# A change to a kernel

A Trainium2 kernel in Tile for eight cores. Each change is traced through the code before it is run; then its result is given, and at the end why.

## The inputs

From the reference program:

~~~python
D_MODEL = 2048
BATCH = 1
SEQ = 256
DEPTH = 1
CHUNK = 64
N_MEM = 256
MIX_WIDTH = D_MODEL
CONV_CH = MIX_WIDTH // 2
CONV_WIDTH = 31
SGU_CH = MIX_WIDTH - CONV_CH
SGU_GROUPS = 8
SGU_GROUP_DIM = SGU_CH // SGU_GROUPS
GMLP_CHUNK = 128
XA_HEADS = 4
XA_HEAD_DIM = D_MODEL // XA_HEADS
D_FF = 5632
MACARON_SCALE = 0.5
RMS_EPS = 1e-6
LN_EPS = 1e-5
kernel_name = "hybrid_conformer_conv_gmlp_macaron"
_drawn_inputs = setup_float32
def setup_float32(seed: int = 0) -> dict:
    key = jax.random.key(0)
    ks = jax.random.split(key, 32)
    L, D, F = DEPTH, D_MODEL, D_FF
    def nrm(k, shape, fan_in):
        return jax.random.normal(k, shape, jnp.float32) * (fan_in ** -0.5)
    def gain(k, shape):
        return 1.0 + 0.05 * jax.random.normal(k, shape, jnp.float32)
    def bias(k, shape, s=0.02):
        return s * jax.random.normal(k, shape, jnp.float32)
    return {
        "x": jax.random.normal(ks[0], (BATCH, SEQ, D), jnp.float32),
        "mem": jax.random.normal(ks[1], (BATCH, N_MEM, D), jnp.float32),
        "ffn1_norm": gain(ks[2], (L, D)),
        "ffn1_w_in": nrm(ks[3], (L, D, 2 * F), D),
        "ffn1_w_out": nrm(ks[4], (L, F, D), F),
        "mix_norm": gain(ks[5], (L, D)),
        "w_mix_in": nrm(ks[6], (L, D, 2 * CONV_CH + 2 * SGU_CH), D),
        "conv_w": nrm(ks[7], (L, CONV_WIDTH, CONV_CH), CONV_WIDTH),
        "conv_b": bias(ks[8], (L, CONV_CH)),
        "conv_ln_g": gain(ks[9], (L, CONV_CH)),
        "conv_ln_b": bias(ks[10], (L, CONV_CH)),
        "sgu_ln_g": gain(ks[11], (L, SGU_CH)),
        "sgu_ln_b": bias(ks[12], (L, SGU_CH)),
        "sgu_w": nrm(ks[13], (L, SGU_GROUPS, GMLP_CHUNK, GMLP_CHUNK), GMLP_CHUNK),
        "sgu_b": 1.0 + 0.1 * jax.random.normal(ks[14], (L, SGU_GROUPS, GMLP_CHUNK), jnp.float32),
        "out_norm_conv": gain(ks[15], (L, CONV_CH)),
        "out_norm_sgu": gain(ks[16], (L, SGU_CH)),
        "w_mix_out": nrm(ks[17], (L, MIX_WIDTH, D), MIX_WIDTH),
        "xattn_norm": gain(ks[18], (L, D)),
        "mem_norm": gain(ks[19], (L, D)),
        "w_q": nrm(ks[20], (L, D, D), D),
        "w_kv": nrm(ks[21], (L, D, 2 * D), D),
        "w_o": nrm(ks[22], (L, D, D), D),
        "ffn2_norm": gain(ks[23], (L, D)),
        "ffn2_w_in": nrm(ks[24], (L, D, 2 * F), D),
        "ffn2_w_out": nrm(ks[25], (L, F, D), F),
        "final_norm": gain(ks[26], (D,)),
    }
def setup_float32(seed=0):
    import zlib
    import numpy as np
    out = dict(_drawn_inputs(seed))
    spreads = {}
    factors = {'conv_b': 2.772,
     'conv_ln_b': 5.714,
     'sgu_ln_g': 3.541,
     'sgu_ln_b': 8.0,
     'xattn_norm': 8.0,
     'mem_norm': 8.0,
     'ffn2_norm': 3.941}
    for name, (base, spread) in spreads.items():
        noise = np.random.default_rng([zlib.crc32(name.encode()), seed]).standard_normal(out[name].shape)
        drawn = base * np.exp(spread * noise) if base else spread * noise
        out[name] = __import__('jax').numpy.asarray(drawn.astype(out[name].dtype))
    for name, factor in factors.items():
        out[name] = (out[name] * factor).astype(out[name].dtype)
    return out
def setup_inputs():
    return {k: jnp.asarray(v).astype(jnp.bfloat16) for k, v in setup_float32(0).items()}
~~~

## The kernel

This version passes the check below. Parts that the changes do not touch are left out, as marked.

~~~python
from contextlib import ExitStack, contextmanager
import concourse.bass as bass
import concourse.tile as tile
from concourse import mybir
from concourse.masks import make_identity
BF = mybir.dt.bfloat16
H = mybir.dt.float16
F32 = mybir.dt.float32
I32 = mybir.dt.int32
ALU = mybir.AluOpType
ACTF = mybir.ActivationFunctionType
AX = mybir.AxisListType
GROUPS = [list(range(8))]
ALL8 = ("core_a", "core_b", "hbm")
D = 2048
KT = 16
# ... lines 17 to 19 left out
def input_shard_spec():
    v = (None, ALL8)
    return {
# ... lines 23 to 35 left out
        "sgu_b": (None, ALL8, None),
        "out_norm_conv": v,
        "out_norm_sgu": v,
        "w_mix_out": (None, None, ALL8),
        "w_q": (None, None, ("core_a", "core_b")),
# ... lines 41 to 48 stand in the diff
        lat, pe, tmin = next(g)
        live.append([max(lat, tmin), prio, pe, g])
    t = 0.0
    while live:
        now = [x for x in live if x[0] <= t + 0.05]
# ... lines 54 to 61 stand in the diff
        except StopIteration:
            live.remove(x)
def kernel(tc, ins, outs):
    nc = tc.nc
    V, A, G, T, S = nc.vector, nc.scalar, nc.gpsimd, nc.tensor, nc.sync
    ET = mybir.EngineType
    pid_s = S.partition_id()
    pid_v = V.partition_id()
    with ExitStack() as es:
        es.enter_context(nc.allow_non_contiguous_dma(reason="small vectors"))
        const = es.enter_context(tc.tile_pool(name="const", bufs=1))
        wpool = es.enter_context(tc.tile_pool(name="wpool", bufs=1))
        act = es.enter_context(tc.tile_pool(name="act", bufs=1))
        work = es.enter_context(tc.tile_pool(name="work", bufs=2))
        psA = es.enter_context(tc.tile_pool(name="psA", bufs=5, space=bass.MemoryType.PSUM))
        psB = es.enter_context(tc.tile_pool(name="psB", bufs=3, space=bass.MemoryType.PSUM))
# ... lines 78 to 92 stand in the diff
        S.dma_start(out=vec1[:], in_=ins["ffn1_norm"][0, :].rearrange("(k p) -> k p", p=128))
        xn_t = act.tile([128, 2, D], BF, name="xn", tag="natA")
        xn = [xn_t[:, 0, :], xn_t[:, 1, :]]
        load(xn[0], ins["x"][0, 0:128, :])
        idf = const.tile([128, 128], F32, name="idf")
        make_identity(nc, idf[:])
        idb = const.tile([128, 128], BF, name="idb")
        V.tensor_copy(out=idb[:], in_=idf[:])
        idh = const.tile([128, 128], H, name="idh")
        V.tensor_copy(out=idh[:], in_=idf[:])
        onesf = const.tile([128, 128], F32, name="onesf")
        V.memset(onesf[:], 1.0)
        onesb = const.tile([128, 128], BF, name="onesb")
# ... lines 106 to 108 left out
        vecs = const.tile([64, 128], BF, name="vecs")
        V.memset(vecs[:], 0.0)
        apad = const.tile([128, 30 + 256], H, name="apad")
        V.memset(apad[:, 0:30], 0.0)
        sel = const.tile([128, 64], F32, name="sel")
        V.tensor_copy(out=sel[:], in_=idf[:, bass.ds((pid_v % 2) * 64, 64)])
# ... lines 115 to 118 left out
        def ffn_loads(pre, w_in, w_out):
            wv = w_in[0].rearrange("(k p) f -> p k f", p=128)
            win, wout, todo = [], [], []
            def one_in(gu, c0, cn, off, kc):
                if len(win) <= kc:
                    win.append(wpool.tile([128, 8, 1408], BF, name=f"{pre}win{kc}", tag=f"win{kc}"))
                load(
                    win[kc][:, :, off : off + cn],
                    wv[:, kc * 8 : kc * 8 + 8, bass.ds(pid_s * FPC + (gu * 5632 + c0), cn)],
                )
            def one_out(k):
                kp = 128 if k < 5 else 64
                t = wpool.tile([128, D], BF, name=f"{pre}wout{k}", tag=f"wout{k}")
                if k == 5:
                    G.memset(t[64:128, :], 0.0)
                load(t[:kp, :], w_out[0, F0[k] : F0[k] + kp, :])
                wout.append(t)
            for (gu, c0, cn), off in zip(SEG, OFF):
                for kc in range(2):
                    todo.append(lambda gu=gu, c0=c0, cn=cn, off=off, kc=kc: one_in(gu, c0, cn, off, kc))
            for k in range(6):
                todo.append(lambda k=k: one_out(k))
            return win, wout, todo
        win1, wout1, todo = ffn_loads("f1", ins["ffn1_w_in"], ins["ffn1_w_out"])
        todo[0]()
        todo[1]()
        load(xn[1], ins["x"][0, 128:256, :])
# ... lines 146 to 148 left out
        for h in range(2):
            t = const.tile([128, 256], BF, name=f"xso{h}")
            S.dma_start(out=t[:], in_=ins["x"][0, h * 128 : (h + 1) * 128, bass.ds(pid_s * 256, 256)])
            xs_own.append(t)
        wmi = wpool.tile([128, KT, 4, 128], BF, name="wmi")
        wmiv = ins["w_mix_in"][0].rearrange("(k p) f -> p k f", p=128)
# ... lines 155 to 190 stand in the diff
            return vT[:, row[nm] + i : row[nm] + i + 1]
        def rpow(out, ss, scale, eps, n=1):
# ... lines 193 to 210 stand in the diff
            A.activation(jk[:], src, ACTF.Square, accum_out=ss[:])
            rpow(r, ss[:], 1.0 / D, RMS_EPS)
        ex, sem = {}, {}
        cur = [None]
        @contextmanager
        def phase(stream, bufs):
            for nm, (shape, tag) in bufs.items():
                ex[nm] = act.tile(shape, H, name=nm, tag=tag)
            with tc.collective(
                replica_groups=GROUPS, shared_outs=[ex[n][:] for n in bufs], sems=len(bufs), stream=stream
            ) as c:
# ... lines 222 to 235 stand in the diff
        def off_g(f):
            return f * 128 if f < 2 else 640 + (f - 2) * 128
        def off_u(f):
            return 256 + f * 128 if f < 2 else 1024 + (f - 2) * 128
        def new_hid():
            hid = work.tile([128, 6, 128], H, name="hid")
            V.memset(hid[64:128, 5, :], 0.0)
            return hid
        def hid_evac(hid, f, gp, up, Rb):
            n = 128 if f < 5 else 64
            g = work.tile([128, 128], F32, name="ff_g", tag="w512", bufs=8)
            V.tensor_tensor(g[:n, :], gp, Rb[:n, :], ALU.mult)
            u = work.tile([128, 128], F32, name="ff_u", tag="w512", bufs=8)
            V.tensor_tensor(u[:n, :], up, Rb[:n, :], ALU.mult)
            th = work.tile([128, 128], F32, name="ff_th", tag="w512", bufs=8)
            A.activation(th[:n, :], g[:n, :], ACTF.Tanh, scale=0.5)
            V.tensor_tensor(u[:n, :], g[:n, :], u[:n, :], ALU.mult)
            V.scalar_tensor_tensor(hid[:n, f, :], th[:n, :], 1.0, u[:n, :], ALU.add, ALU.mult)
        def ffn_tile(win, xk, Rb, hid, f):
            ps = psA.tile([128, 2, 128], F32, name="ffps", tag="a")
            if f < 5:
                in_mm(win, xk, ps[:, 0, :], off_g(f))
                in_mm(win, xk, ps[:, 1, :], off_u(f))
                hid_evac(hid, f, ps[:, 0, :], ps[:, 1, :], Rb)
            else:
                in_mm(win, xk, ps[:, 0, :], 512)
                hid_evac(hid, f, ps[64:128, 0, :], ps[0:64, 0, :], Rb)
        def out_T(wout, hid, send, q):
            ps = psA.tile([128, 4, 128], F32, name="fops", tag="a")
            for c in range(4):
# ... lines 266 to 277 stand in the diff
            V.tensor_tensor(t1[:], r[:, 0:4, :], r[:, 4:8, :], ALU.add)
            t2 = work.tile([128, 2, 256], H, name="s8b", tag="w1k", bufs=5)
            V.tensor_tensor(t2[:], t1[:, 0:2, :], t1[:, 2:4, :], ALU.add)
            t3 = work.tile([128, 256], F32, name="s8c", tag="w1k", bufs=5)
            V.tensor_tensor(t3[:], t2[:, 0, :], t2[:, 1, :], ALU.add)
            return t3
        def x_pay(x, gname):
            pay = work.tile([128, 258], H, name="xpay", tag="pay", bufs=3)
            sq = work.tile([128, 2, 128], BF, name="xsq", tag="w512", bufs=8)
            A.activation(sq[:], x[:], ACTF.Square)
            for c in range(2):
                V.tensor_scalar(pay[:, c * 128 : c * 128 + 128], x[:, c, :], gcol(gname, c), None, ALU.mult)
            return pay, sq
        def x_send(pay, sq, nm):
# ... lines 292 to 299 stand in the diff
            V.tensor_reduce(out=st[:], in_=v, axis=AX.X, op=ALU.add)
            return st
        def bcast_rows(cols, n):
            dg = work.tile([128, 2, 128], F32, name="bdg", tag="w1k", bufs=5)
            for i in range(n):
                V.tensor_scalar(dg[:, i, :], idf[:], cols[:, i : i + 1], None, ALU.mult)
            ps = psB.tile([128, 2, 128], F32, name="bps", tag="s")
            T.matmul(ps[:, 0:n, :], onesf[:], dg[:, 0:n, :], start=True, stop=True)
            return ps
        def recv_x(nm):
            st = recv_stat(nm, 256, 1)
            r = work.tile([128, 1], F32, name="rx")
            rpow(r[:], st[:], 1.0 / D, RMS_EPS)
            e = ex[nm]
# ... lines 314 to 316 left out
        def rb_of(r):
            ps = bcast_rows(r, 1)
            Rb = work.tile([128, 128], F32, name="Rb")
            A.copy(Rb[:], ps[:, 0, :])
            return Rb
        x1, x2, x3, x3n, Rx, hid1, xres = {}, {}, {}, {}, {}, {}, {}
        xT = act.tile([128, KT, 256], H, name="xT", tag="xT")
        g1T = const.tile([128, 16], F32, name="g1T")
        gch = const.tile([128, 1], F32, name="gch")
        diag = const.tile([128, 31, 128], BF, name="diag")
# ... lines 327 to 333 stand in the diff
            r0 = 0
            for nm, src, n in [
                ("mem", ins["mem_norm"][0, :], 16),
                ("mix", ins["mix_norm"][0, :], 2),
                ("xattn", ins["xattn_norm"][0, :], 2),
                ("ffn2", ins["ffn2_norm"][0, :], 2),
                ("gconv", ins["out_norm_conv"][0, :], 1),
                ("gsgu", ins["out_norm_sgu"][0, :], 1),
            ]:
                G.dma_start(out=vecs[r0 : r0 + n, :], in_=src.rearrange("(k p) -> k p", p=128))
                row[nm] = r0
                r0 += n
            G.dma_start(out=vecs[r0 : r0 + 31, :], in_=ins["conv_w"][0, :, :])
            row["convw"] = r0
            def bload(nm, src, n):
                t = const.tile([128, n], BF, name=nm)
                G.dma_start(out=t[:], in_=src.partition_broadcast(128))
                w[nm] = t
            w["sw"] = const.tile([128, 128], BF, name="sw")
            G.dma_start(out=w["sw"][:], in_=ins["sgu_w"][0, 0, :, :])
            for nm, src in [("cb", ins["conv_b"][:, :]), ("sb", ins["sgu_b"][0, :, :])]:
                w[nm] = const.tile([128, 128], BF, name=nm)
                G.memset(w[nm][:], 0.0)
                G.dma_start(out=w[nm][0:1, :], in_=src)
            bload("clg", ins["conv_ln_g"][0, :], 128)
            bload("clb", ins["conv_ln_b"][0, :], 128)
            bload("slg", ins["sgu_ln_g"][0, :], 128)
            bload("slb", ins["sgu_ln_b"][0, :], 128)
            bload("gfin", ins["final_norm"][:], 256)
# ... lines 363 to 371 left out
        def residuals():
            for h in range(2):
                pt = psB.tile([128, 2, 128], BF, name="xrp", tag="s")
# ... lines 375 to 382 left out
        def ffn1():
            yield (0, 0.3, 0)
            pv1 = psB.tile([128, 16], BF, name="pv1", tag="s")
            T.transpose(pv1[:], vec1[:], idb[0:16, 0:16])
            V.tensor_copy(out=g1T[:], in_=pv1[:])
            rr = work.tile([128, 2], F32, name="xrr")
            for h in range(2):
                hid1[h] = new_hid()
            ps = {}
            def gates(h, fs):
                for f in fs:
                    ps[h, f] = psA.tile([128, 2, 128], F32, name="ffps", tag="a")
                    in_mm(win1, xk1(h), ps[h, f][:, 0, :], off_g(f))
            def ups(h, fs):
                for f in fs:
                    in_mm(win1, xk1(h), ps[h, f][:, 1, :], off_u(f))
                    hid_evac(hid1[h], f, ps[h, f][:, 0, :], ps[h, f][:, 1, :], Rx[h])
            transpose_g(xn[0], g1T, xT, 0)
            row_ss(xn[0], rr[:, 0:1])
            gates(0, (0, 1))
            transpose_g(xn[1], g1T, xT, 1)
            row_ss(xn[1], rr[:, 1:2])
            small_loads()
            gates(1, (0, 1))
            for h in range(2):
                Rx[h] = rb_of(rr[:, h : h + 1])
            ups(0, (0, 1))
            ups(1, (0, 1))
            gates(0, (2, 3, 4))
            for h in range(2):
                ffn_tile(win1, xk1(h), Rx[h], hid1[h], 5)
            late_consts()
            ups(0, (2, 3, 4))
            diags(0, 31)
            for h, f in ((1, 2), (1, 3), (1, 4)):
# ... lines 418 to 428 stand in the diff
        def chain(h, ready):
            yield (0, 0, ready)
            t3 = sum8(f"rs1_{h}")
            x = act.tile([128, 2, 128], F32, name=f"x1_{h}", tag=f"x{h}", bufs=2)
            V.scalar_tensor_tensor(x[:].rearrange("p c t -> p (c t)"), t3[:], 0.25, xres[h][:].rearrange("p c t -> p (c t)"), ALU.mult, ALU.add)
            x1[h] = x
            pay, sq = x_pay(x, "mix")
            yield (2.2, 0.1, 0)
            x_send(pay, sq, f"e2_{h}")
            yield (HOP + 0.8, 2.1, 0)
            xk, r = recv_x(f"e2_{h}")
            pg = psA.tile([128, 2, 128], F32, name="mig", tag="a")
            for b in (1, 0):
                for k in range(KT):
                    T.matmul(pg[:, b, :], wmi[:, k, b, :], xk(k), start=(k == 0), stop=(k == KT - 1))
            Rb = rb_of(r)
            t = work.tile([128, 2, 128], F32, name="mi_t", tag="w1k", bufs=5)
            V.tensor_tensor(t[:], pg[:], Rb[:].unsqueeze(1).to_broadcast([128, 2, 128]), ALU.mult)
            th = work.tile([128, 128], F32, name="mi_th", tag="w512", bufs=8)
            A.activation(th[:], t[:, 1, :], ACTF.Tanh, scale=0.5)
            V.scalar_tensor_tensor(apad[:, 30 + h * 128 : 30 + h * 128 + 128], th[:], 1.0, t[:, 0, :], ALU.add, ALU.mult)
            yield (0, 2.1, 0)
            pu = psA.tile([128, 2, 128], F32, name="miu", tag="a")
            for k in range(KT):
                T.matmul(pu[:, 0, :], xk(k), wmi[:, k, 3, :], start=(k == 0), stop=(k == KT - 1))
            for k in range(KT):
                T.matmul(pu[:, 1, :], wmi[:, k, 2, :], xk(k), start=(k == 0), stop=(k == KT - 1))
            st = work.tile([128, 4], F32, name="mi_st")
            vs = work.tile([128, 128], F32, name="mi_vs")
            A.activation(vs[:], pu[:, 0, :], ACTF.Gelu, scale=r[:], accum_out=st[:, 2:3])
            jk = work.tile([128, 128], F32, name="mi_jk", tag="w512", bufs=8)
            A.activation(jk[:], vs[:], ACTF.Square, accum_out=st[:, 3:4])
            us = work.tile([128, 128], F32, name="mi_us")
            V.tensor_tensor(us[:], pu[:, 1, :], Rb[:], ALU.mult)
            A.activation(us[:], us[:], ACTF.Gelu)
            yield (0.1, 2.1, 0)
            pc = psB.tile([128, 128], F32, name="cps", tag="s")
            T.matmul(pc[:], onesb[:], w["cb"][:], start=True, stop=False)
            for k in range(31):
                T.matmul(pc[:], apad[:, h * 128 + k : h * 128 + k + 128], diag[:, k, :], start=False, stop=(k == 30))
# ... lines 469 to 476 stand in the diff
            V.tensor_scalar(mv[:].rearrange("p a b -> p (a b)"), s4[:], 1.0 / 1024, None, ALU.mult)
            mu = mv[:, :, 0]
            var = work.tile([128, 2], F32, name="mm_var")
            V.tensor_tensor(var[:], mu, mu, ALU.mult)
            V.tensor_tensor(var[:], mv[:, :, 1], var[:], ALU.subtract)
            rs = work.tile([128, 2], F32, name="mm_rs")
            rpow(rs[:], var[:], 1.0, LN_EPS, 2)
            pay = work.tile([128, 260], H, name="ypay", tag="pay", bufs=3)
            vn = work.tile([128, 128], F32, name="mm_vn", tag="w512", bufs=8)
            V.tensor_scalar(vn[:], vs[:], mv[:, 1, 0:1], rs[:, 1:2], ALU.subtract, ALU.mult)
            V.tensor_tensor(vn[:], vn[:], w["slg"][:], ALU.mult)
            vb = work.tile([128, 128], H, name="mm_vb", tag="w512", bufs=8)
            V.tensor_tensor(vb[:], vn[:], w["slb"][:], ALU.add)
            yield (1.9, 0.2, 0)
            pm = psB.tile([128, 128], F32, name="mmps", tag="s")
            T.matmul(pm[:], onesb[:], w["sb"][:], start=True, stop=False)
            T.matmul(pm[:], vb[:], swT[:], start=False, stop=True)
            yb = work.tile([128, 128], F32, name="mm_yb", tag="w512", bufs=8)
            V.tensor_tensor(yb[:], pm[:], us[:], ALU.mult)
            sq = work.tile([128, 128], BF, name="mm_sq", tag="w512", bufs=8)
            A.activation(sq[:], yb[:], ACTF.Square)
            V.tensor_scalar(pay[:, 128:256], yb[:], gcol("gsgu", 0), None, ALU.mult)
            sst = work.tile([128, 2], F32, name="mm_ss")
            z = work.tile([128, 128], F32, name="mm_z", tag="w512", bufs=8)
            V.tensor_scalar(z[:], cs[:], mv[:, 0, 0:1], rs[:, 0:1], ALU.subtract, ALU.mult)
            V.tensor_tensor(z[:], z[:], w["clg"][:], ALU.mult)
            V.tensor_tensor(z[:], z[:], w["clb"][:], ALU.add)
            th = work.tile([128, 128], F32, name="mm_th", tag="w512", bufs=8)
            A.activation(th[:], z[:], ACTF.Tanh, scale=0.5)
            y2 = work.tile([128, 128], H, name="mm_y2", tag="w512", bufs=8)
            V.scalar_tensor_tensor(y2[:], th[:], 1.0, z[:], ALU.add, ALU.mult)
            jk = work.tile([128, 128], F32, name="mi_jk", tag="w512", bufs=8)
            A.activation(jk[:], y2[:], ACTF.Square, scale=0.5, accum_out=sst[:, 0:1])
            yield (1.6, 0.2, 0)
            pss = psB.tile([128, 1], F32, name="ssps", tag="s")
            T.matmul(pss[:], sq[:], onesb[:, 0:1], start=True, stop=True)
            pt = psB.tile([128, 128], H, name="mmpt", tag="s")
# ... lines 514 to 521 stand in the diff
            r = work.tile([128, 2], F32, name="mo_r")
            rpow(r[:], st[:], 1.0 / 1024, RMS_EPS, 2)
            ps = psA.tile([128, 2, 2, 128], F32, name="mops", tag="a")
# ... lines 525 to 531 stand in the diff
            t = work.tile([128, 2, 2, 128], F32, name="mo_t", tag="w2k")
            for c in range(2):
                V.tensor_tensor(t[:, c, :, :], ps[:, c, :, :], Rb[:], ALU.mult)
            x = act.tile([128, 2, 128], F32, name=f"x2_{h}", tag=f"x{h}", bufs=2)
            V.tensor_tensor(x[:], t[:, :, 0, :], t[:, :, 1, :], ALU.add)
            V.tensor_tensor(x[:], x[:], x1[h][:], ALU.add)
            x2[h] = x
            pay, sq = x_pay(x, "xattn")
            yield (2.6, 0.1, 0)
            x_send(pay, sq, f"e5_{h}")
            yield (HOP + 0.5, 2.2, 0)
            nm = f"e5_{h}"
            e = ex[nm]
            xq = work.tile([128, KT, 64], H, name="xq", tag="w2k")
            src = e[:, :, 0:256].rearrange("p r (j t) -> p r j t", j=2)
            for j in range(2):
                V.tensor_copy(out=xq[:].rearrange("p (r j) t -> p r j t", j=2)[:, :, j, :], in_=src[:, :, j, bass.ds((pid_v % 2) * 64, 64)])
            st = recv_stat(nm, 256, 1)
            psq = psA.tile([128, 4, 64], F32, name="atq", tag="a")
# ... lines 551 to 557 stand in the diff
            V.tensor_copy(out=qT[:], in_=psq[:])
            r = work.tile([64, 1], F32, name="at_r")
            rpow(r[:], ps1[:], 512.0 / D, 512.0 * RMS_EPS)
            yield (0.5, 0.4, 0)
            if "kown" not in w:
                w["kown"] = True
                h2 = (pid_v // 2) * 2
                V.tensor_copy(out=kown[:].rearrange("p (a b) m -> p a (b m)", a=2), in_=ex["ek"][:, bass.ds(h2, 2), :])
            pss = psB.tile([64, 256], F32, name="atps", tag="s")
            for dt in range(4):
                T.matmul(pss[:], qT[:, dt, :], kown[:, dt, :], start=(dt == 0), stop=(dt == 3))
# ... lines 569 to 571 left out
            V.tensor_scalar(nb[:], mx[:], r[:], -1.0, ALU.mult, ALU.mult)
            ee = work.tile([64, 256], F32, name="at_e", tag="w1k", bufs=5)
            sm = work.tile([64, 1], F32, name="at_sm")
            A.activation(ee[:], pss[:], ACTF.Exp, bias=nb[:], scale=r[:], accum_out=sm[:])
            rc = work.tile([64, 1], F32, name="at_rc")
            V.reciprocal(out=rc[:], in_=sm[:])
            P = work.tile([64, 256], H, name="at_P", tag="w512", bufs=8)
            V.tensor_scalar(P[:], ee[:], rc[:], None, ALU.mult)
            yield (2.2, 0.2, 0)
            pt = psB.tile([128, 2, 64], H, name="atpt", tag="s")
# ... lines 582 to 589 stand in the diff
            e = ex[f"e6_{h}"][:].rearrange("p (hh tq) (mt t) -> p hh tq mt t", tq=2, mt=2)
            ps = psA.tile([128, 2, 128], F32, name="aops", tag="a")
            for c in range(2):
                i = 0
                for hh in range(4):
                    for mt in range(2):
                        T.matmul(ps[:, c, :], Bt[:, hh * 2 + mt, c * 128 : c * 128 + 128], e[:, hh, :, mt, :], start=(i == 0), stop=(i == 7))
                        i += 1
            x = act.tile([128, 2, 128], F32, name=f"x3_{h}", tag=f"x{h}", bufs=2)
            V.tensor_tensor(x[:], ps[:], x2[h][:], ALU.add)
            x3[h] = x
            pay, sq = x_pay(x, "ffn2")
            yield (1.0, 0.2, 0)
            x_send(pay, sq, f"e7_{h}")
            pt = psB.tile([128, 2, 128], F32, name="x3p", tag="s")
            for c in range(2):
                T.transpose(pt[:, c, :], x[:, c, :], idf[:])
            t = act.tile([128, 256], F32, name=f"x3n_{h}")
            A.copy(t[:], pt[:].rearrange("p c t -> p (c t)"))
            x3n[h] = t
            yield (HOP + 0.3, 0.1, 0)
            xk, r = recv_x(f"e7_{h}")
            hid = new_hid()
            for f in (0, 1, 5, 2, 3, 4):
                yield (0, 2.1 if f < 5 else 1.1, 0)
                if f == 0:
                    Rb2 = rb_of(r)
                ffn_tile(win2, xk, Rb2, hid, f)
            if h == 0:
                while not w.get("inB"):
# ... lines 620 to 630 stand in the diff
            V.scalar_tensor_tensor(x4[:], t3[:], 0.25, x3n[h][:], ALU.mult, ALU.add)
            pay = work.tile([128, 258], H, name="fpay", tag="pay", bufs=3)
            jk = work.tile([128, 256], BF, name="fjk", tag="w512", bufs=8)
# ... lines 634 to 641 stand in the diff
            rpow(r[:], st[:], 1.0 / D, RMS_EPS)
            o = work.tile([128, 8, 256], BF, name="fo", tag="big")
            V.tensor_scalar(o[:], ex[f"e9_{h}"][:, :, 0:256], r[:], None, ALU.mult)
            S.dma_start(out=outs[0][0, h * 128 : (h + 1) * 128, :], in_=o[:].rearrange("p r c -> p (r c)"))
        def kv_mm(wk_, ps, dt):
# ... lines 647 to 672 stand in the diff
                yield (1.0, 1.0, 0)
            vall = ex["ev"][:].rearrange("p r (d m) -> p r d m", d=2)
            for hh in range(4):
                ps = psA.tile([128, 2, 256], F32, name="Bps", tag="a")
                for mt in range(2):
                    i = 0
                    for R in (2 * hh, 2 * hh + 1):
                        for dt in range(2):
                            T.matmul(ps[:, mt, :], vall[:, R, dt, mt * 128 : mt * 128 + 128], w["wo"][:, R * 2 + dt, :], start=(i == 0), stop=(i == 3))
                            i += 1
                A.copy(Bt[:, hh * 2 : hh * 2 + 2, :], ps[:])
# ... lines 684 to 707 stand in the diff
                "rs1_1": ([128, 8, 256], "s1"),
                "e2_0": ([128, 8, 258], "s2"),
                "e2_1": ([128, 8, 258], "s3"),
                "e3_0": ([128, 8, 8], "t0"),
                "e4_0": ([128, 8, 260], "s4"),
                "e3_1": ([128, 8, 8], "t1"),
            }),
            ("kv", {"ek": ([128, 8, 512], "natA"), "ev": ([128, 8, 512], "xT")}),
            ("p2", {
                "e5_0": ([128, 8, 258], "s5"),
                "e4_1": ([128, 8, 260], "s0"),
                "e6_0": ([128, 8, 128], "u0"),
                "e5_1": ([128, 8, 258], "s1"),
                "e7_0": ([128, 8, 258], "s2"),
                "e6_1": ([128, 8, 128], "u1"),
                "e7_1": ([128, 8, 258], "s3"),
            }),
# ... lines 725 to 732 left out
        def ensure(nm):
            while nm not in ex:
                if open_ctx:
                    open_ctx.pop().__exit__(None, None, None)
                stream, bufs = SCHED.pop(0)
                c = phase(stream, bufs)
                c.__enter__()
# ... lines 740 to 749 stand in the diff
~~~

## The check

Each version is built for the chip and then run in the instruction-level simulator with its race detector on. The run must end, and the outputs must be finite and agree with the reference within bounds. A version can fail by a data race, a semaphore race, a deadlock, NaN or inf, wrong values, a read of memory that it has not written, or a refusal by the build. The simulator fills memory that was never written with NaN and refuses most reads of bytes that still belong to an earlier tile. Tile gives a tile its slot at its first write; tiles of one tag take their slots in the order in which the code first writes them, while other ready work may be reordered; a deadlock over slots is found when the kernel is built.

## Change 1, to the kernel above

~~~diff
--- before.py
+++ after.py
@@ -41,8 +41,25 @@
         "w_o": (None, None, ALL8),
     }
 HOP, HOP3, HOP6 = 3.6, 2.0, 2.6
-DEPTH2 = 2
-T0 = 10.0
+BEHIND = {
+    "rs1_0": 3,
+    "rs1_1": 0,
+    "e2_0": 3,
+    "e2_1": 2,
+    "e3_0": 2,
+    "e3_1": 0,
+    "e4_0": 4,
+    "ek": 0,
+    "ev": 0,
+    "e5_0": 2,
+    "e4_1": 1,
+    "e6_0": 1,
+    "e5_1": 1,
+    "e7_0": 1,
+    "e6_1": 1,
+    "e7_1": 20,
+}
+T0, TK, TV = 10.0, 17.0, 21.0
 def run_steps(threads):
     live = []
     for prio, g in threads:
@@ -54,8 +71,8 @@
         if not now:
             t = min(x[0] for x in live)
             continue
-        x = min(now, key=lambda z: (z[1], z[0]))
-        t += x[2]
+        x = min(now, key=lambda z: (0 if z[2] < 0.25 else z[1], z[0]))
+        print("STEP %.1f prio %d pe %.1f" % (t, x[1], x[2])); t += x[2]
         try:
             lat, pe, tmin = next(x[3])
             x[0], x[2] = max(t + lat, tmin), pe
@@ -78,15 +95,17 @@
         loads = []
         depth = [3]
         queue = []
+        gate = [None]
+        def after(i, on, why):
+            tc.add_manual_dep(
+                i.ins, on.ins.name, mybir.DependencyInfo(mybir.DependencyClass.Sync, mybir.DependencyReason.DATA), reason=why
+            )
         def load(out, in_):
             i = S.dma_start(out=out, in_=in_)
-            if len(loads) >= depth[0]:
-                tc.add_manual_dep(
-                    i.ins,
-                    loads[-depth[0]].ins.name,
-                    mybir.DependencyInfo(mybir.DependencyClass.Sync, mybir.DependencyReason.DATA),
-                    reason="pace loads",
-                )
+            if gate[0] is not None:
+                after(i, gate[0], "behind a send")
+            elif len(loads) >= depth[0]:
+                after(i, loads[-depth[0]], "pace loads")
             loads.append(i)
             return i
         vec1 = const.tile([16, 128], BF, name="vec1")
@@ -155,36 +174,34 @@
         for b in (1, 0, 2, 3):
             load(wmi[:, :, b, :], wmiv[:, :, bass.ds(pid_s * 128 + b * 1024, 128)])
         wkvv = ins["w_kv"][0].rearrange("(k p) f -> p k f", p=128)
-        def load_mem():
-            t = act.tile([128, 2, D], BF, name="memn", tag="natA")
-            for h in range(2):
-                load(t[:, h, :], ins["mem"][0, h * 128 : (h + 1) * 128, :])
-            return [t[:, 0, :], t[:, 1, :]]
-        def load_16(v, tag, nm):
-            t = wpool.tile([128, KT, 256], BF, name=nm, tag=tag)
+        def get(nm, shape, tag, dt=BF):
+            if nm not in w:
+                w[nm] = wpool.tile(shape, dt, name=nm, tag=tag)
+            return w[nm]
+        def q_mem(h):
+            if "memn" not in w:
+                w["memn"] = act.tile([128, 2, D], BF, name="memn", tag="natA")
+            load(w["memn"][:, h, :], ins["mem"][0, h * 128 : (h + 1) * 128, :])
+        def q_16(nm, tag, v, c):
+            load(get(nm, [128, KT, 256], tag)[:, c * 8 : c * 8 + 8, :], v[:, c * 8 : c * 8 + 8, :])
+        def q_mo(b):
+            v = ins["w_mix_out"][0].rearrange("(k p) f -> p k f", p=128)
+            load(get(f"wmo{b}", [128, 8, 256], f"wout{4+b}")[:], v[:, b * 8 : b * 8 + 8, :])
+        def q_q(c):
+            wqv = ins["w_q"][0].rearrange("(k p) f -> p k f", p=128)
+            load(get(f"wq{c}", [128, 4, 512], f"wout{c}")[:], wqv[:, c * 4 : c * 4 + 4, :])
+        wov = ins["w_o"][0].rearrange("(k p) f -> p k f", p=128)
+        w = {}
+        def two(fn, *a):
             for c in range(2):
-                load(t[:, c * 8 : c * 8 + 8, :], v[:, c * 8 : c * 8 + 8, :])
-            return t
-        def load_kv(b):
-            return load_16(wkvv[:, :, bass.ds(pid_s * 256 + b * 2048, 256)], f"wk{b}", f"wkv{b}")
-        def load_wo():
-            return load_16(ins["w_o"][0].rearrange("(k p) f -> p k f", p=128), "wk0", "wo")
-        def load_mo():
-            v = ins["w_mix_out"][0].rearrange("(k p) f -> p k f", p=128)
-            r = []
-            for b in range(2):
-                t = wpool.tile([128, 8, 256], BF, name=f"wmo{b}", tag=f"wout{4+b}")
-                load(t[:], v[:, b * 8 : b * 8 + 8, :])
-                r.append(t)
-            return r
-        def load_q():
-            wqv = ins["w_q"][0].rearrange("(k p) f -> p k f", p=128)
-            r = []
-            for c in range(4):
-                t = wpool.tile([128, 4, 512], BF, name=f"wq{c}", tag=f"wout{c}")
-                load(t[:], wqv[:, c * 4 : c * 4 + 4, :])
-                r.append(t)
-            return r
+                queue.append(lambda c=c: fn(*a, c))
+        two(q_mem)
+        two(q_16, "wk", "wk0", wkvv[:, :, bass.ds(pid_s * 256, 256)])
+        two(q_16, "wv", "wk1", wkvv[:, :, bass.ds(pid_s * 256 + 2048, 256)])
+        two(q_mo)
+        for c in range(4):
+            queue.append(lambda c=c: q_q(c))
+        two(q_16, "wo", "wk0", wov)
         vT = const.tile([128, 64], F32, name="vT")
         row = {}
         def gcol(nm, i):
@@ -193,18 +210,20 @@
             p = ss.shape[0]
             V.tensor_scalar(out, ss, scale, eps, ALU.mult, ALU.add)
             G.tensor_tensor(out, out, mhalf[0:p, 0:n], ALU.pow)
+        def transpose_q(src, gT, dst, h, q):
+            pt = psB.tile([128, 4, 128], BF, name="npt", tag="s")
+            for j in range(4):
+                T.transpose(pt[:, j, :], src[:, (q * 4 + j) * 128 : (q * 4 + j + 1) * 128], idb[:])
+            if q % 2 == 0:
+                gb = gT[:, q * 4 : q * 4 + 4].unsqueeze(2).to_broadcast([128, 4, 128])
+                V.tensor_tensor(dst[:, q * 4 : q * 4 + 4, h * 128 : (h + 1) * 128], pt[:], gb, ALU.mult)
+            else:
+                for j in range(4):
+                    k = q * 4 + j
+                    A.activation(dst[:, k, h * 128 : (h + 1) * 128], pt[:, j, :], ACTF.Copy, scale=gT[:, k : k + 1])
         def transpose_g(src, gT, dst, h):
             for q in range(4):
-                pt = psB.tile([128, 4, 128], BF, name="npt", tag="s")
-                for j in range(4):
-                    T.transpose(pt[:, j, :], src[:, (q * 4 + j) * 128 : (q * 4 + j + 1) * 128], idb[:])
-                if q % 2 == 0:
-                    gb = gT[:, q * 4 : q * 4 + 4].unsqueeze(2).to_broadcast([128, 4, 128])
-                    V.tensor_tensor(dst[:, q * 4 : q * 4 + 4, h * 128 : (h + 1) * 128], pt[:], gb, ALU.mult)
-                else:
-                    for j in range(4):
-                        k = q * 4 + j
-                        A.activation(dst[:, k, h * 128 : (h + 1) * 128], pt[:, j, :], ACTF.Copy, scale=gT[:, k : k + 1])
+                transpose_q(src, gT, dst, h, q)
         def row_ss(src, r):
             jk = work.tile([128, D], BF, name="nxs", tag="big")
             ss = work.tile([128, 1], F32, name="nss")
@@ -222,14 +241,19 @@
                 sem.update(zip(bufs, c.sems))
                 cur[0] = c
                 yield
-        def gather(nm, src):
-            ensure(nm)
-            inc = cur[0].remote_dma_broadcast_einops(ex[nm][:].bitcast(I32), src.bitcast(I32), remote_sem=sem[nm], repeat="R p f -> S p R f")
+        def send(nm, src, last, pattern):
+            print("SEND", nm); ensure(nm)
+            inc = cur[0].remote_dma_broadcast_einops(ex[nm][:].bitcast(I32), src.bitcast(I32), remote_sem=sem[nm], **pattern)
             cur[0].wait_inc(sem[nm], inc, acquire=[ex[nm][:]])
-        def a2a(nm, src):
-            ensure(nm)
-            inc = cur[0].remote_dma_broadcast_einops(ex[nm][:].bitcast(I32), src.bitcast(I32), remote_sem=sem[nm], rearrange="R p S f -> S p R f")
-            cur[0].wait_inc(sem[nm], inc, acquire=[ex[nm][:]])
+            gate[0] = last
+            for _ in range(BEHIND.get(nm, 0)):
+                if queue:
+                    queue.pop(0)()
+            gate[0] = None
+        def gather(nm, src, last):
+            send(nm, src, last, {"repeat": "R p f -> S p R f"})
+        def a2a(nm, src, last):
+            send(nm, src, last, {"rearrange": "R p S f -> S p R f"})
         def in_mm(win, xk, ps, off):
             for k in range(KT):
                 T.matmul(ps, win[k // 8][:, k % 8, off : off + 128], xk(k), start=(k == 0), stop=(k == KT - 1))
@@ -266,12 +290,12 @@
                 ct = q * 4 + c
                 for k in range(6):
                     T.matmul(ps[:, c, :], wout[k][:, ct * 128 : ct * 128 + 128], hid[:, k, :], start=(k == 0), stop=(k == 5))
-            A.copy(send[:, q * 4 : q * 4 + 4, :], ps[:])
+            return A.copy(send[:, q * 4 : q * 4 + 4, :], ps[:])
         def out_N(wout, hid, send, q):
             ps = psA.tile([128, 512], F32, name="fops2", tag="a")
             for k in range(6):
                 T.matmul(ps[:], hid[:, k, :], wout[k][:, q * 512 : q * 512 + 512], start=(k == 0), stop=(k == 5))
-            A.copy(send[:, q * 512 : q * 512 + 512], ps[:])
+            return A.copy(send[:, q * 512 : q * 512 + 512], ps[:])
         def sum8(nm):
             r = ex[nm]
             t1 = work.tile([128, 4, 256], H, name="s8a", tag="w2k")
@@ -292,8 +316,8 @@
             ps = psB.tile([128, 1], F32, name="ssps", tag="s")
             for c in range(2):
                 T.matmul(ps[:], sq[:, c, :], onesb[:, 0:1], start=(c == 0), stop=(c == 1))
-            V.tensor_copy(out=pay[:, 256:258].bitcast(F32), in_=ps[:])
-            gather(nm, pay[:])
+            last = V.tensor_copy(out=pay[:, 256:258].bitcast(F32), in_=ps[:])
+            gather(nm, pay[:], last)
         def recv_stat(nm, c0, n):
             st = work.tile([128, n], F32, name=f"rst{n}")
             v = ex[nm][:, :, c0 : c0 + 2 * n].bitcast(F32).rearrange("p r s -> p s r")
@@ -327,7 +351,6 @@
         swT = const.tile([128, 128], BF, name="swT")
         kown = const.tile([128, 4, 256], H, name="kown")
         Bt = const.tile([128, 8, 256], H, name="Bt")
-        w = {}
         def xk1(h):
             return lambda k: xT[:, k, h * 128 : (h + 1) * 128]
         def small_loads():
@@ -418,11 +441,11 @@
                 ffn_tile(win1, xk1(h), Rx[h], hid1[h], f)
             residuals()
             for h in range(2):
-                send = work.tile([128, 16, 128], H, name="rs_send", tag="big")
+                snd = work.tile([128, 16, 128], H, name="rs_send", tag="big")
                 for q in range(4):
                     yield (0, 1.6, 0)
-                    out_T(wout1, hid1[h], send, q)
-                a2a(f"rs1_{h}", send[:].rearrange("p (s c) t -> p s (c t)", s=8))
+                    last = out_T(wout1, hid1[h], snd, q)
+                a2a(f"rs1_{h}", snd[:].rearrange("p (s c) t -> p s (c t)", s=8), last)
             w["ffn1"] = True
             yield (0, 0, 0)
         mixst = {}
@@ -469,8 +492,8 @@
             cs = work.tile([128, 128], F32, name="mi_cs")
             A.activation(cs[:], pc[:], ACTF.Identity, accum_out=st[:, 0:1])
             jk2 = work.tile([128, 128], F32, name="mi_jk", tag="w512", bufs=8)
-            A.activation(jk2[:], cs[:], ACTF.Square, accum_out=st[:, 1:2])
-            gather(f"e3_{h}", st[:].bitcast(H))
+            last = A.activation(jk2[:], cs[:], ACTF.Square, accum_out=st[:, 1:2])
+            gather(f"e3_{h}", st[:].bitcast(H), last)
             yield (HOP3 + 0.8, 0, 0)
             s4 = recv_stat(f"e3_{h}", 0, 4)
             mv = work.tile([128, 2, 2], F32, name="mm_mv")
@@ -514,8 +537,8 @@
             T.transpose(pt[:], y2[:], idh[:])
             V.tensor_scalar(pay[:, 0:128], pt[:], gch[:], None, ALU.mult)
             V.tensor_copy(out=sst[:, 1:2], in_=pss[:])
-            V.tensor_copy(out=pay[:, 256:260].bitcast(F32), in_=sst[:])
-            gather(f"e4_{h}", pay[:])
+            last = V.tensor_copy(out=pay[:, 256:260].bitcast(F32), in_=sst[:])
+            gather(f"e4_{h}", pay[:], last)
             yield (HOP + 0.3, 2.1, 0)
             e = ex[f"e4_{h}"]
             st = recv_stat(f"e4_{h}", 256, 2)
@@ -525,7 +548,7 @@
             for c in range(2):
                 for b in range(2):
                     for R in range(8):
-                        T.matmul(ps[:, c, b, :], w["wmo"][b][:, R, c * 128 : c * 128 + 128], e[:, R, b * 128 : b * 128 + 128], start=(R == 0), stop=(R == 7))
+                        T.matmul(ps[:, c, b, :], w[f"wmo{b}"][:, R, c * 128 : c * 128 + 128], e[:, R, b * 128 : b * 128 + 128], start=(R == 0), stop=(R == 7))
             pb = bcast_rows(r, 2)
             Rb = work.tile([128, 2, 128], F32, name="mo_Rb", tag="w1k", bufs=5)
             A.copy(Rb[:], pb[:])
@@ -551,7 +574,7 @@
             for dt in range(4):
                 for k in range(KT):
                     w["q%d" % h] = True
-                    T.matmul(psq[:, dt, :], w["wq"][k // 4][:, k % 4, dt * 128 : dt * 128 + 128], xq[:, k, :], start=(k == 0), stop=(k == KT - 1))
+                    T.matmul(psq[:, dt, :], w[f"wq{k // 4}"][:, k % 4, dt * 128 : dt * 128 + 128], xq[:, k, :], start=(k == 0), stop=(k == KT - 1))
             ps1 = psB.tile([64, 1], F32, name="atp1", tag="s")
             T.matmul(ps1[:], sel[:], st[:], start=True, stop=True)
             qT = work.tile([128, 4, 64], H, name="qT", tag="w512", bufs=8)
@@ -582,8 +605,8 @@
             for mt in range(2):
                 T.transpose(pt[:, mt, :], P[:, mt * 128 : mt * 128 + 128], idh[0:64, 0:64])
             pay = work.tile([128, 128], H, name="ppay", tag="pay", bufs=3)
-            V.tensor_copy(out=pay[:], in_=pt[:].rearrange("p a b -> p (a b)"))
-            gather(f"e6_{h}", pay[:])
+            last = V.tensor_copy(out=pay[:], in_=pt[:].rearrange("p a b -> p (a b)"))
+            gather(f"e6_{h}", pay[:], last)
             yield (HOP6 + 0.3, 1.1, 0)
             while not w.get("B"):
                 yield (1.0, 0, 0)
@@ -620,11 +643,11 @@
                     yield (0.5, 0, 0)
             else:
                 w["inB"] = True
-            send = work.tile([128, D], H, name="rs_send", tag="big")
+            snd = work.tile([128, D], H, name="rs_send", tag="big")
             for q in range(4):
                 yield (0.2, 1.6, 0)
-                out_N(wout2, hid, send, q)
-            a2a(f"rs2_{h}", send[:].rearrange("p (s c) -> p s c", s=8))
+                last = out_N(wout2, hid, snd, q)
+            a2a(f"rs2_{h}", snd[:].rearrange("p (s c) -> p s c", s=8), last)
             yield (HOP + 0.5, 0, 0)
             t3 = sum8(f"rs2_{h}")
             x4 = work.tile([128, 256], F32, name="x4", tag="w1k", bufs=5)
@@ -634,8 +657,8 @@
             ss = work.tile([128, 1], F32, name="fss")
             A.activation(jk[:], x4[:], ACTF.Square, accum_out=ss[:])
             V.tensor_tensor(pay[:, 0:256], x4[:], w["gfin"][:], ALU.mult)
-            V.tensor_copy(out=pay[:, 256:258].bitcast(F32), in_=ss[:])
-            gather(f"e9_{h}", pay[:])
+            last = V.tensor_copy(out=pay[:, 256:258].bitcast(F32), in_=ss[:])
+            gather(f"e9_{h}", pay[:], last)
             yield (HOP + 2.0, 0, 0)
             st = recv_stat(f"e9_{h}", 256, 1)
             r = work.tile([128, 1], F32, name="fr")
@@ -647,26 +670,28 @@
             for k in range(KT):
                 T.matmul(ps[:, dt, :], wk_[:, k, dt * 128 : dt * 128 + 128], w["memT"][:, k, :], start=(k == 0), stop=(k == KT - 1))
         def memory():
-            yield (0, 2.2, 15)
+            yield (0, 0.3, 12)
             w["memT"] = act.tile([128, KT, 256], H, name="memT", tag="xT")
             rm = work.tile([128, 2], F32, name="mrr")
             for h in range(2):
-                transpose_g(w["memn"][h], vT[:, row["mem"] : row["mem"] + 16], w["memT"], h)
-                row_ss(w["memn"][h], rm[:, h : h + 1])
-            pb = bcast_rows(rm, 2)
-            Rm = work.tile([128, 256], F32, name="Rm", tag="Rm", bufs=1)
-            A.copy(Rm[:], pb[:].rearrange("p a t -> p (a t)"))
+                for q in range(4):
+                    transpose_q(w["memn"][:, h, :], vT[:, row["mem"] : row["mem"] + 16], w["memT"], h, q)
+                    yield (0.5, 0.3, 0)
             for b, nm in ((0, "ek"), (1, "ev")):
                 ps = psA.tile([128, 2, 256], F32, name="kvps", tag="a")
                 for dt in range(2):
-                    yield (0, 2.1, 0)
+                    yield (0, 2.1, TK if b == 0 else TV)
+                    if b == 0:
+                        row_ss(w["memn"][:, dt, :], rm[:, dt : dt + 1])
                     kv_mm(w["wk"] if b == 0 else w["wv"], ps, dt)
+                if b == 0:
+                    yield (0, 0.5, 0)
+                    pb = bcast_rows(rm, 2)
+                    Rm = work.tile([128, 256], F32, name="Rm", tag="Rm", bufs=1)
+                    A.copy(Rm[:], pb[:].rearrange("p a t -> p (a t)"))
                 t = work.tile([128, 2, 256], H, name="kvt")
-                V.tensor_tensor(t[:], ps[:], Rm[:].unsqueeze(1).to_broadcast([128, 2, 256]), ALU.mult)
+                w[nm + "l"] = V.tensor_tensor(t[:], ps[:], Rm[:].unsqueeze(1).to_broadcast([128, 2, 256]), ALU.mult)
                 w[nm] = t
-                if b == 0:
-                    w["wo"] = load_wo()
-            w["kv_done"] = True
         def make_B():
             yield (0, 1.0, 41)
             while not w.get("ev_sent"):
@@ -684,24 +709,6 @@
                 if hh < 3:
                     yield (0, 1.0, 0)
             w["B"] = True
-        def loader():
-            yield (0, 0, 1)
-            depth[0] = DEPTH2
-            w["memn"] = load_mem()
-            w["wk"] = load_kv(0)
-            w["wv"] = load_kv(1)
-            while not w.get("ffn1"):
-                yield (0.5, 0, 0)
-            w["wmo"] = load_mo()
-            w["wq"] = load_q()
-            while "wo" not in w:
-                yield (0.5, 0, 0)
-            for f in todo2[0:8]:
-                f()
-            while not w.get("q1"):
-                yield (0.5, 0, 0)
-            for f in todo2[8:]:
-                f()
         SCHED = [
             ("p1", {
                 "rs1_0": ([128, 8, 256], "s0"),
@@ -740,10 +747,11 @@
                 open_ctx.append(c)
                 if stream == "kv":
                     for n in ("ek", "ev"):
-                        gather(n, w[n][:].rearrange("p d m -> p (d m)"))
+                        gather(n, w[n][:].rearrange("p d m -> p (d m)"), w[n + "l"])
                     w["ev_sent"] = True
         win2, wout2, todo2 = ffn_loads("f2", ins["ffn2_w_in"], ins["ffn2_w_out"])
+        queue += todo2
         ensure("rs1_0")
         with tc.manual_schedule():
-            run_steps([(3, ffn1()), (0, chain(0, T0)), (1, chain(1, T0 + 6.6)), (4, memory()), (4, make_B()), (2, loader())])
+            run_steps([(3, ffn1()), (0, chain(0, T0)), (2, chain(1, T0 + 6.6)), (1, memory()), (4, make_B())] )
             open_ctx.pop().__exit__(None, None, None)
~~~

### Trace

1. Hunks in order:
- `BEHIND` maps sends to a number of queued loads; `TK, TV` are added, `T0` stays 10.0 and `DEPTH2` goes.
- `run_steps` treats any step with pe < 0.25 as priority 0, and prints.
- `load` takes a dependency on `gate[0]` or paces by depth.
- `q_mem`, `q_16`, `q_mo`, `q_q` fill `queue`. Tags: natA, wk0, wk1, wout4/5, wout0-3, then wk0 again for wo.
- `transpose_q` is split out of `transpose_g`.
- `send` pops `BEHIND[nm]` loads after each send; `out_T`, `out_N` and the payload writers return their last instruction.
- `w["wmo"]` and `w["wq"]` become `w["wmo0"]`, `w["wq0"]` and so on.
- `memory` yields per quarter; `loader` is removed; `queue += todo2`; the priorities change.

2. New names. `get` stores under `wk`, `wv`, `wo`, `wmo{b}`, `wq{c}`, and the readers use exactly these. `gate`'s `last` is always written before its send, so that dependency points backwards. `print` emits no instruction. `kv_done` has no reader in the printed lines.

3. Queue contents, in order: mem 2, wk 2, wv 2, mo 2, q 4, wo 2. That is 14 loads, then `todo2`. `ffn_loads` adds two loads (kc 0, 1) per entry of `SEG`, then six wout loads. `SEG` is left out, but a lower bound follows from the reads. `off_g` uses columns 0-255 and 640-1023; `off_u` uses 256-511 and 1024-1407. One `SEG` entry has one `gu`, so one contiguous source run. The order gate, up, gate, up needs at least 4 entries, hence at least 8 win loads.

4. Scheduler, early part (a step adds its pe to t, then runs).
- ffn1: t = 0.3; its four quarters end at 6.7 and send rs1_0, which pops mem0, mem1, wk c0.
- chain 0 runs at 11.5. ffn1 sends rs1_1 at 13.1 and ends.
- memory's first quarter runs at 13.4; memn was already queued by rs1_0. The xn and xT readers were issued in ffn1, so the reuse of natA and xT closes.
- 13.8: e2_0 pops wk c1, wv c0, wv c1.
- chain 1 starts at 16.6. chain 0's mix runs at 20.3.
- 20.4: e2_1 pops mo0, mo1. The wout4/5 readers ended with ffn1.
- 24.9: e3_0 pops q0, q1.

5. Could wo take wk0 before wk is read? memory has priority 1 and chain 1 has 2. kv_mm for b = 0 runs at 27.3 and 29.4, the `ek` product at 29.9, b = 1 at 32.0 and 34.3. chain 0 sends e4_0 at 34.5, popping q2, q3, wo0, wo1. Both wk readers stand earlier, so the slot can be released.

6. Does the kv phase find its data and freed slots? chain 1 runs mig at 36.6 and miu at 38.7; chain 0's mops runs at 40.8; chain 1 sends e3_1 at 42.9, still inside p1. At 44.0 e5_0 calls `ensure`, which closes p1 and opens kv, with `w["ek"]` and `w["ev"]` set since 34.3. Then p2 opens: the old users of s1, s2 and s3 (rs1_1, e2_0, e2_1) have all been read by 38.7. Closed.

7. Loads of `win2` from there.
- e5_0 at 44.0 pops 2 (win loads 0, 1).
- make_B runs hh 0 to 2 at 45.9, 46.9 and 47.9; chain 0's q projection at 50.3.
- e4_1 at 50.5 pops 1 (load 2). make_B ends at 51.5.
- chain 0's softmax at 51.9; e6_0 at 54.3 pops 1 (load 3).
- chain 1's mops at 56.5; chain 0's aops at 58.3.
- e5_1 at 59.2 pops 1 (load 4).
- e7_0 at 59.5 pops 1 (load 5).
Check against the table: 3+0+3+2+2+0+4 = 14 empties the first part exactly, and 2+1+1+1+1 = 6 win loads have been issued. Only `"e6_1": 1` and `"e7_1": 20` remain, and both belong to chain 1.

8. Do those come before chain 0 reads `win2`? chain 0 becomes ready at 63.4 (HOP + 0.3). chain 1, ready at 63.3, runs its q projection to 65.5 and then waits with ready 66.0, pe 0.4, priority 2. As 0.4 is not below 0.25, it keeps priority 2. chain 0 receives e7_0 at 65.6. Its tiles have priority 0 and zero latency: f = 0 at 67.7, f = 1 at 69.8, f = 5 at 70.9, f = 2 at 73.0, f = 3 at 75.1, f = 4 at 77.2. Each next tile is ready at once, so chain 1 gets no turn before the last one. Neither e6_1 nor e7_1 has been sent.

9. First bad read. With the least possible `SEG` of four entries, taken in column order, loads 0-5 cover columns 0 to the end of the second gate run at 1023 in both kc tiles. The f = 2 tile runs `in_mm(win, xk, ps[:, 1, :], off_u(f))` with `off_u(2)` = 1024. It reads `win2[0][:, :, 1024:1152]`, whose load is number 6, and `win2[1]` likewise from number 7. Neither instruction has been issued. Another order or more entries would change only which columns are missing, because the six tiles together read all 1408 columns of both kc tiles and six loads cannot fill them.

10. Can the dependency tracking repair this? The loads come later in program order, so tracking makes them wait for the reads, not the reads for them. The removed `loader` issued `todo2[0:8]` once `"wo" in w`, well before these tiles; no line replaces that for the last two loads. The slot's bytes in columns 1024-1407 belong to `f1win0` and `f1win1`. A hang is not implied, as a later write after a read closes no cycle.

11. Robustness: if chain 1's 0.4 step had run early, e6_1 would add load 6. Load 7 would still need e7_1, which follows e6_1 by at least HOP6 + 0.3, the aops step and 1.0 more. This is roughly 5 after e6_1, with chain 0 preferred throughout.

12. Remaining places. `out_N` of chain 0 waits for `inB`, set after chain 1's tiles and so after e7_1 pops the wout loads; wq and wmo are read by then, so that reuse closes. The transposes in `transpose_q` write `pt` in bf16 from bf16 as before.

13. Weighing: the fault of steps 8 to 9 follows from the deterministic issue order, not from chip timing. The forecast is a refused read of `win2` columns that the tile has not written, with no earlier fault found.

Verdict before the run: it reads memory that it has not written, or goes out of bounds (chance of passing: 5 in 100).

### Result

The version read memory that it had not written, or went out of bounds.

~~~text
concourse.bass_interp.WorkerFailure: Worker process crashed during simulation: 1 (exit code 1), 2 (exit code 1), 3 (exit code 1), 4 (exit code 1), 5 (exit code 1), 6 (exit code 1), 7 (exit code 1), 8 (exit code 1)
Worker 1 raised RuntimeError: Attempt to read data for sbuf tensor f2win0_1627 (id: 189) accessed memory that's potentially conflicting with
- f1win0_142 (line 143, id: 17)
(The other workers' errors are in this exception's `raised`,
~~~

## Trying a fix

Step 9 found it: `f2win0_1627` (id 189) is `win2[0]`, read in chain 0's tiles while bytes still belong to `f1win0_142` (id 17, line 143). The message is cut there. Two more pops by e7_0 must complete both halves; `f2win1` shares the slip.

~~~diff
--- before.py
+++ after.py
@@ -56,5 +56,5 @@
     "e6_0": 1,
     "e5_1": 1,
-    "e7_0": 1,
+    "e7_0": 3,
     "e6_1": 1,
     "e7_1": 20,
~~~

Pops after the first 14 become 2+1+1+1+3 = 8, likely all of `win2`: the removed `loader` also split at `todo2[0:8]`. They precede chain 0's tiles. The load behind e6_1 is then the first of `wout2`, whose `wout0` slot chain 1's q projection has released; e7_1 drains five more before `inB`. No tile is added. The risks are the left-out `SEG` and a later fault the first one hid. Chance of passing: 86 in 100.

The patched version passed the check.

The pass bears out that eight input loads suffice, and with step 3's lower bound that there are exactly eight; the left-out `SEG` had made this a guess. The patch cures the fault: loads 6 and 7 are now issued behind `e7_0`, before chain 0's tiles, instead of behind chain 1's later sends. The tiles now wait for them, as they must, and the first `wout2` load moves up from `e7_1` to `e6_1`. It was not run on a chip.

## Why change 1 failed

The deciding rule is the check's: the simulator refuses most reads of bytes that still belong to an earlier tile, the one here included, and a load issued after its read cannot feed it. Before the change `loader` issued `todo2[0:8]` once `wo` existed, which put these loads ahead of the tiles. On a chip the result would likely be wrong too: the matmul would multiply by whatever the slot held, likely FFN1 weights (not run).

The trace in hindsight. Step 8 decided it, with step 7's count of six; both hold. Steps 3 and 9 touched the left-out `SEG`: the lower bound of 8 loads follows from printed offsets, but which columns were missing was an assumption, as step 9 said. The failing run does not confirm f = 2 or column 1024. The trace named no second fault, and none showed.

To carry over. When loads are moved from a dedicated loader into a queue drained by sends, add up the pops issued before each consumer's first read, in the order the step scheduler really gives, and compare with the loads that the consumer needs.
